# A change to a kernel

A Trainium2 kernel in raw Bass. Each change is traced through the code before it is run; then its result is given, and at the end why.

## The inputs

From the reference program:

~~~python
D_MODEL = 1024
BATCH = 1
SEQ = 512
DEPTH = 1
D_MIX = D_MODEL
D_RG = D_MIX // 2
D_SC = D_MIX - D_RG
RG_HEADS = 8
RG_HEAD_DIM = D_RG // RG_HEADS
RG_CONV = 4
RG_C = 8.0
SC_GROUPS = 8
SC_CONV = 3
D_IN_PROJ = 2 * D_RG + 3 * D_SC
N_GROUPS = 4
EXPERTS_PER_GROUP = 8
N_EXPERTS = N_GROUPS * EXPERTS_PER_GROUP
TOP_K = 2
D_EXPERT = D_MODEL // 4
LN_EPS = 1e-5
DEEPNORM_ALPHA = (2 * DEPTH) ** 0.25
DEEPNORM_BETA = (8 * DEPTH) ** -0.25
kernel_name = "hymba_rglru_shortconv_hmoe_deepnorm"
_drawn_inputs = setup_inputs
def setup_inputs(seed: int = 0) -> dict:
    key = jax.random.key(seed)
    ks = jax.random.split(key, 24)
    f32 = jnp.float32
    nrm = lambda k, shape, scale: jax.random.normal(k, shape, f32) * scale
    x = jax.random.normal(ks[0], (BATCH, SEQ, D_MODEL), f32)
    w_in = nrm(ks[1], (D_MODEL, D_IN_PROJ), D_MODEL ** -0.5)
    rg_conv_w = nrm(ks[2], (RG_CONV, D_RG), RG_CONV ** -0.5)
    rg_conv_b = nrm(ks[3], (D_RG,), 0.02)
    rg_gate_a_w = nrm(ks[4], (RG_HEADS, RG_HEAD_DIM, RG_HEAD_DIM), RG_HEAD_DIM ** -0.5)
    rg_gate_a_b = nrm(ks[5], (D_RG,), 0.02)
    rg_gate_x_w = nrm(ks[6], (RG_HEADS, RG_HEAD_DIM, RG_HEAD_DIM), RG_HEAD_DIM ** -0.5)
    rg_gate_x_b = nrm(ks[7], (D_RG,), 0.02)
    u = jax.random.uniform(ks[8], (D_RG,), f32, 0.9, 0.999)
    sq = u ** (1.0 / RG_C)
    rg_lambda = jnp.log(sq) - jnp.log1p(-sq)
    sc_conv_w = nrm(ks[9], (SC_CONV, D_SC), SC_CONV ** -0.5)
    w_out = nrm(ks[10], (D_MIX, D_MODEL), D_MIX ** -0.5) * DEEPNORM_BETA
    ln1_g = 1.0 + nrm(ks[11], (D_MODEL,), 0.02)
    ln1_b = nrm(ks[12], (D_MODEL,), 0.02)
    router_group_w = nrm(ks[13], (D_MODEL, N_GROUPS), D_MODEL ** -0.5)
    router_group_b = nrm(ks[14], (N_GROUPS,), 0.01)
    router_expert_w = nrm(ks[15], (D_MODEL, N_EXPERTS), D_MODEL ** -0.5)
    router_expert_b = nrm(ks[16], (N_EXPERTS,), 0.01)
    exp_w_gate = nrm(ks[17], (N_EXPERTS, D_MODEL, D_EXPERT), D_MODEL ** -0.5)
    exp_w_up = nrm(ks[18], (N_EXPERTS, D_MODEL, D_EXPERT), D_MODEL ** -0.5)
    exp_w_down = nrm(ks[19], (N_EXPERTS, D_EXPERT, D_MODEL), D_EXPERT ** -0.5) * DEEPNORM_BETA
    ln2_g = 1.0 + nrm(ks[20], (D_MODEL,), 0.02)
    ln2_b = nrm(ks[21], (D_MODEL,), 0.02)
    return {"x": x, "w_in": w_in, "rg_conv_w": rg_conv_w, "rg_conv_b": rg_conv_b,
            "rg_gate_a_w": rg_gate_a_w, "rg_gate_a_b": rg_gate_a_b,
            "rg_gate_x_w": rg_gate_x_w, "rg_gate_x_b": rg_gate_x_b,
            "rg_lambda": rg_lambda, "sc_conv_w": sc_conv_w, "w_out": w_out,
            "ln1_g": ln1_g, "ln1_b": ln1_b,
            "router_group_w": router_group_w, "router_group_b": router_group_b,
            "router_expert_w": router_expert_w, "router_expert_b": router_expert_b,
            "exp_w_gate": exp_w_gate, "exp_w_up": exp_w_up, "exp_w_down": exp_w_down,
            "ln2_g": ln2_g, "ln2_b": ln2_b}
def setup_inputs(seed=0):
    import zlib
    import numpy as np
    out = dict(_drawn_inputs(seed))
    spreads = {}
    factors = {'rg_gate_a_b': 36.758,
     'rg_gate_x_b': 35.302,
     'router_group_b': 18.269,
     'router_expert_b': 8.0,
     'ln2_g': 8.72,
     'ln2_b': 8.116}
    for name, (base, spread) in spreads.items():
        noise = np.random.default_rng([zlib.crc32(name.encode()), seed]).standard_normal(out[name].shape)
        drawn = base * np.exp(spread * noise) if base else spread * noise
        out[name] = __import__('jax').numpy.asarray(drawn.astype(out[name].dtype))
    for name, factor in factors.items():
        out[name] = (out[name] * factor).astype(out[name].dtype)
    return out
~~~

## The kernel

This version passes the check below. Parts that the changes do not touch are left out, as marked.

~~~python
from contextlib import ExitStack
import concourse.bass as bass
from concourse import mybir
F32 = mybir.dt.float32
F32R = mybir.dt.float32r
BF16 = mybir.dt.bfloat16
F16 = mybir.dt.float16
U32 = mybir.dt.uint32
I32 = mybir.dt.int32
ALU = mybir.AluOpType
ACT = mybir.ActivationFunctionType
AX = mybir.AxisListType.X
P = 128
BLOCK = 64
RING = 6
FIRST = RING + 1
TOP_K = 2
RG_C = 8.0
LN_EPS = 1e-5
ALPHA = 2.0 ** 0.25
FAR = 1e30
RNE = 12582912.0
NO_ROW = 4096.0
WARM_UP_START = 20
WARM_UP_COUNTS = 30
WARM_UP_FIRST = 8
LOG_TERMS = 9
def hybrid_moe_layer(
    nc, x, w_in, rg_conv_w, rg_conv_b, rg_gate_a_w, rg_gate_a_b, rg_gate_x_w, rg_gate_x_b,
    rg_lambda, sc_conv_w, w_out, ln1_g, ln1_b, router_group_w, router_group_b,
    router_expert_w, router_expert_b, exp_w_gate, exp_w_up, exp_w_down, ln2_g, ln2_b, out,
):
    _, T, D = x.shape
    RG_TAPS, D_RG = rg_conv_w.shape
    SC_TAPS, D_SC = sc_conv_w.shape
    N_GROUPS = router_group_w.shape[1]
    N_EXP, _, F = exp_w_gate.shape
    PER_GROUP = N_EXP // N_GROUPS
    NR = N_GROUPS + N_EXP
    TT = T // P
    KT = D // P
    CT = D_RG // P
    H = D // 2
    CHUNK = 2048
    WCOLS = CHUNK // KT
    N_IN = 5 * D_RG // WCOLS
    N_OUT = D * D // P // CHUNK
    N_CHUNKS = N_IN + N_OUT
    HL = 3
    PER_BLOCK = D_RG // WCOLS
    MAX_OVER = TOP_K * T // BLOCK
    ITEMS = N_EXP + MAX_OVER
    assert T == 512 and D == 1024 and D_RG == D_SC == 512 and F == 256 and N_OUT == 4
    PARAMS = RG_TAPS + 4 + SC_TAPS
    P_RGW, P_RGB, P_AB, P_XB, P_LAM, P_SCW = 0, RG_TAPS, RG_TAPS + 1, RG_TAPS + 2, RG_TAPS + 3, RG_TAPS + 4
    with ExitStack() as ctx:
        base = -(-nc.sbuf_base // 64) * 64
        place = [base]
        def at(name, shape, dt, offset):
            return nc.alloc_sbuf_tensor_at(name, shape, dt, offset=offset)
        def sb(name, shape, dt=F32):
            n = 4 if dt != BF16 else 2
            for s in shape[1:]:
                n *= s
            t = at(name, shape, dt, place[0])
            place[0] += -(-n // 32) * 32
            return t
# ... lines 68 to 98 left out
        x_rows = sb("x_rows", [P, ITEMS], U32)
        y_rows = sb("y_rows", [P, ITEMS], U32)
# ... lines 101 to 118 left out
        half_no_row = iota_f[:, 116:117]
        first_place = place[0]
        xres = sb("xres", [P, TT, D])
# ... lines 122 to 126 left out
        xTg = [sb(f"xTg{b}", [P, 4, P]) for b in range(2)]
# ... lines 128 to 136 left out
        SLOT = 24576
# ... lines 138 to 147 left out
        PAD = RG_TAPS - 1
# ... lines 149 to 172 left out
        def y_cols(lo, k, skip):
            c = skip + (lo * KT + k) * P
            return slice(c, c + P)
        def y_tiles(lo, k):
            return y_first[:, :, y_cols(lo, k, 4096)], y_rest[:, y_cols(lo, k, 0)]
        def y_tile(lo, k, t):
            return y_first[:, t, y_cols(lo, k, 4096)] if t < Y3 else y_rest[:, y_cols(lo, k, 0)]
        def by_tiles(src):
            return src[:, 0:Y3 * P].rearrange("p (t n) -> p t n", t=Y3), src[:, Y3 * P:]
# ... lines 182 to 192 left out
        xg = [at(f"xg{b}", [P, H], F32, spare + 2048 * b) for b in range(RING)]
        ys += [at(f"ys{b}", [P, H], F32, spare + 2048 * (RING + b - 4)) for b in range(4, RING)]
        NP = TOP_K * TT
# ... lines 196 to 201 left out
        hot_slot = at("hot_slot", [P, NP, BLOCK], F16, route + 3584)
        hot_x = at("hot_x", [P, NP, N_EXP], F16, route + 5632)
        hot_y = at("hot_y", [P, NP, N_EXP], F16, route + 6656)
# ... lines 205 to 207 left out
        hot_first = at("hot_first", [P, TT, BLOCK], F32, route + 2048)
# ... lines 209 to 211 left out
        DVE_ADDED = 1
        def z_of(t, h):
            return pair_y[t][1][:, h * H:(h + 1) * H] if t < DVE_ADDED else psum[2 * t + h][:, :]
        h1_rows = nc.dram_tensor("h1_rows", (2 * T, H), F32, kind="Internal").ap()
        y_pairs = nc.dram_tensor("y_pairs", (2 * TOP_K * T, H), F32, kind="Internal").ap()
        psum = [ctx.enter_context(nc.psum_tensor(f"bank{b}", [P, 512], F32)) for b in range(8)]
        def sem(name):
            return ctx.enter_context(nc.semaphore(name))
# ... lines 220 to 270 left out
        chosen_ready = sem("chosen_ready")
        counted = sem("counted")
        hot_ready = sem("hot_ready")
        over_hot_ready = sem("over_hot_ready")
        first_hot = sem("first_hot")
        first_summed = sem("first_summed")
        first_half_copied = sem("first_half_copied")
        table_summed = sem("table_summed")
        over_summed = sem("over_summed")
        rows_ready = sem("rows_ready")
        gdiff_ready = sem("gdiff_ready")
        gexp_ready = sem("gexp_ready")
        weights_ready = sem("weights_ready")
        dve = sem("dve_chain")
        act_chain = sem("act_chain")
        xg_zero = sem("xg_zero")
        hid_zero = sem("hid_zero")
        x_gathered = [sem(f"x_gathered{b}") for b in range(RING)]
        y_scattered = [sem(f"y_scattered{b}") for b in range(RING)]
        over_x = sem("over_x")
        over_y = sem("over_y")
        xg_turned = sem("xg_turned")
        xTg_ready = sem("xTg_ready")
        gu_summed = sem("gu_summed")
        gated_ready = sem("gated_ready")
# ... lines 296 to 316 left out
        BLOCK_ORDER = (0, 1, 3, 4, 2)
        def w_in_chunk(c):
            col = BLOCK_ORDER[c // PER_BLOCK] * D_RG + c % PER_BLOCK * WCOLS
            return w_in[:, col:col + WCOLS].rearrange("(k p) n -> p k n", p=P)
        def w_out_chunk(c):
            h, kh = divmod(c - N_IN, 2)
            return w_out[kh * 512:(kh + 1) * 512, h * 512:(h + 1) * 512].rearrange("(k p) n -> p k n", p=P)
        def chunks_used(eng, n):
            if n <= N_IN:
                eng.wait_ge(projected, 2 * n)
            elif n == N_IN + 1:
                eng.wait_ge(out_half, 1)
            else:
                eng.wait_ge(mixed, TT)
        def static(i):
            return isinstance(i, int)
        def gu_of(w, e):
            w = w[e:e + 1] if static(e) else w[bass.ds(e, 1)]
            return w.rearrange("a (h p j) f -> p (a h) (j f)", h=2, p=P)
        def dn_of(e):
            w = exp_w_down[e:e + 1] if static(e) else exp_w_down[bass.ds(e, 1)]
            return w.rearrange("a (p j) d -> p (a j d)", p=P)
        def gu_place(s, which):
            return wgu[s][:, which, :, :].rearrange("p (h j) f -> p h (j f)", h=2)
        def slot_of(q):
            return q if q < FIRST else (q - 1) % RING
        def loads_of(q, r):
            return r + (1 if q < FIRST else (q - 1) // RING + 1)
        def rounds(engine, body):
            head, turns = FIRST + 1, (N_EXP - 1 - (FIRST + 1)) // RING
            for q in range(head):
                body(q, 0)
            with engine.Fori(0, turns) as r:
                for u in range(RING):
                    body(head + u, r)
            for q in range(head + turns * RING, N_EXP):
                body(q, 0)
        def overflow(engine, body):
            n = engine.value_load(n_over[0:1, 0:1], min_val=0, max_val=MAX_OVER)
            with engine.If(n > 0):
                with engine.Fori(0, n) as j:
                    body(j)
        def before(q, r):
            return r * 16 + 16 * (q // RING) if not static(r) else 16 * (r + q // RING)
        def mains(b):
            return 16 * len(range(b, N_EXP, RING))
        def gathered(q, r):
            return before(q, r) + (0 if q % RING == 0 else 16)
        def wait_free(eng, done, i, lag):
            if not static(i) or i >= lag:
                eng.wait_ge(done, i + 1 - lag)
        block = ctx.enter_context(nc.Block())
        @block.sync
        def _(sp_):
            def load_x(h):
                sp_.dma_start(xres[:, :, h * H:(h + 1) * H], x_rows_dram[:, h * H:(h + 1) * H].rearrange("(t p) d -> p t d", p=P)).then_inc(x_in[h], 16)
            def load_first(h):
                ks = slice(h * KT // 2, (h + 1) * KT // 2)
                sp_.dma_start(raw[0][:, :].rearrange("p (k n) -> p k n", k=KT)[:, ks, :], w_in_chunk(0)[:, ks, :]).then_inc(raw_first[h], 16)
# ... lines 376 to 385 left out
            def load_gu(e, s, done):
                sp_.dma_start(gu_place(s, 0), gu_of(exp_w_gate, e)).then_inc(done, 16)
                sp_.dma_start(gu_place(s, 1), gu_of(exp_w_up, e)).then_inc(done, 16)
            def load_dn(e, s, done):
                sp_.dma_start(wdn[s][:, :, :].rearrange("p j d -> p (j d)"), dn_of(e)).then_inc(done, 16)
# ... lines 391 to 410 left out
            sp_.wait_ge(h1_stored, 16 * TT)
            sp_.wait_ge(first_summed, 2)
            load_gu(RING, RING, gu_in[RING])
            def refill(q, r):
                i = q + r * RING
                done = i - RING + (0 if static(r) and q < FIRST + RING else 1)
                s = slot_of(q)
                sp_.wait_ge(gu_summed, done)
                load_gu(i, s, gu_in[s])
                sp_.wait_ge(dn_summed, done)
                load_dn(i, s, dn_in[s])
# ... lines 422 to 432 left out
            def load_over(j):
                e = sp_.value_load(over_exp_i[0:1, bass.ds(j, 1)], min_val=0, max_val=N_EXP - 1)
                sp_.wait_ge(dn_summed, j + N_EXP)
                load_gu(e, 0, gu_in[0])
                load_dn(e, 0, dn_in[0])
            overflow(sp_, load_over)
            sp_.wait_ge(y_scattered[(N_EXP - 4) % RING], mains((N_EXP - 4) % RING))
            sp_.dma_start(ln2g[:, :], row(ln2_g).to_broadcast([P, D])).then_inc(ln2_in, 16)
            sp_.dma_start(ln2b[:, :], row(ln2_b).to_broadcast([P, D])).then_inc(ln2_in, 16)
            n = sp_.value_load(n_over[0:1, 0:1], min_val=0, max_val=MAX_OVER)
            sp_.wait_ge(y_scattered[0], 16 * n + mains(0))
            for i in range(N_EXP - RING, N_EXP):
                if i % RING:
                    sp_.wait_ge(y_scattered[i % RING], mains(i % RING))
            for t in range(TT):
                for k in range(TOP_K):
# ... lines 449 to 454 left out
            for h in range(2):
                sp_.wait_ge(out_ready, TT + h)
                cols = slice(h * H, (h + 1) * H)
                sp_.dma_start(out_rows[(TT - 1) * P:, cols], pair_y[TT - 1][1][:, cols]).then_inc(out_stored, 16)
            sp_.wait_ge(out_stored, 16 * (TT + 1))
        @block.gpsimd
        def _(pool):
# ... lines 462 to 468 left out
            pool.iota(iota_i[:, 4:4 + N_EXP], pattern=[[-1, N_EXP]], base=N_EXP, channel_multiplier=0).then_inc(const_pool, 1)
            pool.iota(iota_i[:, 36:36 + BLOCK], pattern=[[1, BLOCK]], base=0, channel_multiplier=0).then_inc(const_pool, 1)
            for k in range(TOP_K):
                pool.iota(iota_i[:, 100 + TT * k:100 + TT * (k + 1)], pattern=[[2 * P, TT]], base=-int(NO_ROW), channel_multiplier=2).then_inc(const_pool, 1)
# ... lines 473 to 495 left out
            pool.wait_ge(y_ready, CT)
            for j in range(CT):
                pool.memset(sc_pad[j][:, 0:SC_TAPS - 1], 0.0).then_inc(pads_zero, 1)
            for t in range(TT):
                if t == TT - 1:
                    pool.wait_ge(mixed, 2 * TT)
                    for b in range(RING):
                        pool.memset(xg[b][:, :], 0.0).then_inc(xg_zero, 1)
                pool.wait_ge(h1_ready, 2 * t + 2)
                pool.dma_start(h1_rows[2 * t * P:2 * (t + 1) * P, :].rearrange("(p a) h -> p (a h)", a=2), xres[:, t, :]).then_inc(h1_stored, 16)
            pool.wait_ge(routed, TT)
            for b in range(2):
                pool.memset(hid[b][:, :], 0.0).then_inc(hid_zero, 1)
            pool.wait_ge(xg_zero, RING)
            pool.wait_ge(h1_stored, 16 * TT)
            pool.wait_ge(rows_ready, 1)
            def gather(b, rows):
                pool.indirect_dma_start(out=xg[b][:, :], out_offset=None, in_=h1_rows,
                                        in_offset=bass.IndirectOffsetOnAxis(ap=rows, axis=0),
                                        bounds_check=2 * T - 1, oob_is_err=False).then_inc(x_gathered[b], 16)
            def scatter(b, rows):
                pool.indirect_dma_start(out=y_pairs, out_offset=bass.IndirectOffsetOnAxis(ap=rows, axis=0),
                                        in_=ys[b][:, :], in_offset=None,
                                        bounds_check=2 * TOP_K * T - 1, oob_is_err=False).then_inc(y_scattered[b], 16)
            for i in range(1, RING + 1):
                gather(i % RING, x_rows[:, i:i + 1])
            SCATTER_LAG = 2
            for i in range(N_EXP + SCATTER_LAG):
                if 1 <= i and i + RING < N_EXP:
                    pool.wait_ge(xg_turned, i)
                    gather(i % RING, x_rows[:, i + RING:i + RING + 1])
                done = i - SCATTER_LAG
                if done == 0:
                    pool.wait_ge(rows_ready, 2)
                if done >= 0:
                    pool.wait_ge(y_copied, done + 1)
                    scatter(done % RING, y_rows[:, done:done + 1])
            def over_rows(j):
                i, n = j + N_EXP, j * 5
                pool.wait_ge(rows_ready, 4)
                pool.wait_ge(pool_chain, n + 1)
                pool.tensor_tensor(held[:, :], held[:, :], held[:, :], ALU.mult).then_inc(pool_chain, 1)
                pool.tensor_copy(x_row_now[:, :], x_rows[:, bass.ds(i, 1)]).then_inc(pool_chain, 1)
                pool.tensor_copy(y_row_now[:, :], y_rows[:, bass.ds(i, 1)]).then_inc(pool_chain, 1)
                pool.wait_ge(pool_chain, n + 4)
                pool.wait_ge(xg_turned, i - 1)
                pool.tensor_tensor(held[:, :], held[:, :], held[:, :], ALU.mult).then_inc(pool_chain, 1)
                gather(0, x_row_now[:, :])
                pool.wait_ge(pool_chain, n + 5)
                pool.wait_ge(y_copied, i + 1)
                pool.tensor_tensor(held[:, :], held[:, :], held[:, :], ALU.mult).then_inc(pool_chain, 1)
                scatter(0, y_row_now[:, :])
                pool.wait_ge(y_scattered[0], 16 * j + 16 + mains(0))
                pool.wait_ge(pool_chain, n + 6)
            overflow(pool, over_rows)
# ... lines 551 to 558 left out
        def _(act):
# ... lines 560 to 562 left out
            def first_cols(t, h):
                return t[:, h * CHUNK // 2:(h + 1) * CHUNK // 2]
            def split_hi_first(h):
                act.wait_ge(raw_first[h], 16)
                act.activation(first_cols(w_hi[0], h), first_cols(raw[0], h), ACT.Copy).then_inc((w_hi_first, w_hi_ready)[h], 1)
            def split_hi(c):
                act.wait_ge(raw_in[c % 2], 16 * (c // 2 + c % 2))
                if c == N_CHUNKS - 1:
                    act.wait_ge(w_lo_ready, c)
                elif c >= HL:
                    chunks_used(act, c - HL + 1)
                act.activation(w_hi[c][:, :], raw[c % 2][:, :], ACT.Copy).then_inc(w_hi_ready, 1)
# ... lines 575 to 581 left out
            def evacuate(c, func, dst):
                for n in range(2):
                    act.wait_ge(projected, 2 * c + n + 1)
                    act.activation(dst[2 * (c % 2) + n], psum[(2 * c + n) % 4][:, :], func).then_inc(act_evacuated, 1)
            def y_split_hi(k, src):
                act.wait_ge(y_ready, k + 1)
                dst, parts = y_tiles(0, k), by_tiles(src)
                act.activation(dst[0], parts[0], ACT.Copy)
                act.activation(dst[1], parts[1], ACT.Copy).then_inc(y_hi_ready, 1)
# ... lines 591 to 629 left out
            def copy_h1T(t):
                for n in range(2):
                    act.wait_ge(h1_turned, 2 * t + n + 1)
                    if t >= 2:
                        act.wait_ge(logits_summed, t - 1)
                    act.activation(h1T[t % 2][:, 4 * n:4 * n + 4, :], psum[4 + 2 * (t % 2) + n][:, :], ACT.Copy).then_inc(h1T_ready, 1)
# ... lines 636 to 643 left out
            act.activation(vexp[:, :], vdiff[:, :], ACT.Exp).then_inc(gexp_ready, 1)
            def gate(i, b, lag):
                act.wait_ge(gu_summed, i + 1)
                wait_free(act, hid_ready, i, lag)
                act.activation(gated[b][:, :], psum[2 + b][0:BLOCK, 0:F], ACT.Silu).then_inc(gated_ready, 1)
            def copy_y(i, b, yb, scattered):
                act.wait_ge(dn_summed, i + 1)
                if not static(scattered) or scattered > 0:
                    act.wait_ge(y_scattered[yb], scattered)
                act.activation(ys[yb][:, :], psum[6 + b][:, :], ACT.Copy).then_inc(y_copied, 1)
            def copy_main_y(q, r):
                copy_y(q + r * RING, q % 2, q % RING, before(q, r))
            def act_item(q, r):
                if q == N_EXP - 1:
                    copy_main_y(q - 1, r)
                gate(q + r * RING, q % 2, 2)
                if 1 <= q < N_EXP - 1:
                    copy_main_y(q - 1, r)
            rounds(act, act_item)
            copy_main_y(N_EXP - 1, 0)
            def act_over(j):
                gate(j + N_EXP, 0, 1)
                copy_y(j + N_EXP, 0, 0, 16 * j + mains(0))
# ... lines 667 to 680 left out
        def _(pe):
            def keep_busy(bank, n):
                for _ in range(n):
                    pe.transpose(bank[:, 0:P], ident[:, :], ident[:, :])
            pe.wait_ge(ident_done, 2)
            keep_busy(psum[7], WARM_UP_START)
            def turn_x_columns(h):
                pe.wait_ge(x_in[h], 16)
                for k in range(h * KT // 2, (h + 1) * KT // 2):
                    for t in range(TT):
                        mm = pe.transpose(psum[k][:, t * P:(t + 1) * P], xres[:, t, k * P:(k + 1) * P], ident[:, :])
                    mm.then_inc(x_turned, 1)
            turn_x_columns(0)
            def products(dst, a_hi, a_lo, b_hi, b_lo, start, stop):
                pe.matmul(dst, a_hi, b_hi, start=start, stop=False)
                pe.matmul(dst, a_hi, b_lo, start=False, stop=False)
                return pe.matmul(dst, a_lo, b_hi, start=False, stop=stop)
# ... lines 698 to 745 left out
            def out_products(c, t, first, last):
                hi, lo = (w[c][:, :].rearrange("p (k n) -> p k n", k=4) for w in (w_hi, w_lo))
                kh = (c - N_IN) % 2
                bank = psum[(4 if c - N_IN < 2 else 0) + t]
                for k in range(4):
                    mm = products(bank[:, :], y_tile(0, 4 * kh + k, t), y_tile(1, 4 * kh + k, t), hi[:, k, :], lo[:, k, :],
                                  first and k == 0, last and k == 3)
                return mm
# ... lines 754 to 768 left out
            def turn_h1(t):
                if t >= 2:
                    pe.wait_ge(h1T_ready, 2 * (t - 1))
                for n in range(2):
                    pe.wait_ge(h1_ready, 2 * t + n + 1)
                    for k in range(4):
                        mm = pe.transpose(psum[4 + 2 * (t % 2) + n][:, k * P:(k + 1) * P], xres[:, t, (4 * n + k) * P:(4 * n + k + 1) * P], ident[:, :])
                    mm.then_inc(h1_turned, 1)
            def router(t):
                if t == 0:
                    pe.wait_ge(router_in, 16 * 4)
                pe.wait_ge(h1T_ready, 2 * t + 2)
                for k in range(KT):
                    for q in range(2):
                        toks = slice(64 * q, 64 * q + 64)
                        mm = pe.matmul(psum[t][toks, 0:NR], h1T[t % 2][:, k, toks], wr[:, k, :], start=k == 0, stop=k == KT - 1)
                mm.then_inc(logits_summed, 1)
# ... lines 786 to 796 left out
            router(TT - 1)
            keep_busy(psum[7], WARM_UP_COUNTS)
            pe.wait_ge(chosen_ready, 1)
            for t in range(TT + 1):
                dst = psum[0][:, t * N_EXP:(t + 1) * N_EXP]
                for q in range(min(t, TT)):
                    mm = pe.matmul(dst, ones[:, :], chosen_b[:, q, :], start=q == 0, stop=t == TT and q == TT - 1)
                if t < TT:
                    mm = pe.matmul(dst, tri[:, :], chosen_b[:, t, :], start=t == 0, stop=True)
            mm.then_inc(counted, 1)
            keep_busy(psum[7], WARM_UP_FIRST)
            def sum_rows(bank, slots, hots):
                for n in range(NP):
                    for half in range(2):
                        mm = pe.matmul(psum[bank][half * BLOCK:(half + 1) * BLOCK, 0:hots.shape[2]], slots[:, n, :], hots[:, n, :],
                                       start=n == 0, stop=n == NP - 1)
                return mm
            def take_first(js):
                for j in js:
                    for h in range(2):
                        for t in range(TT):
                            feats = xres[:, t, h * H:(h + 1) * H].rearrange("p (m j) -> p j m", j=4)[:, j, :]
                            mm = pe.matmul(psum[4 + j // 2][:, j * P + h * BLOCK:j * P + (h + 1) * BLOCK], feats, hot_first[:, t, :],
                                           start=t == 0, stop=t == TT - 1)
                mm.then_inc(first_summed, 1)
            pe.wait_ge(first_hot, TT)
            take_first((0, 1))
            pe.wait_ge(hot_ready, 2)
            sum_rows(1, hot_slot, hot_x).then_inc(table_summed, 1)
            take_first((2, 3))
            pe.wait_ge(hot_ready, 3)
            sum_rows(6, hot_slot, hot_y).then_inc(table_summed, 1)
            def turn_x(i, b, g, lag, gathered):
                pe.wait_ge(x_gathered[g], gathered)
                wait_free(pe, xTg_ready, i, lag)
                for j in range(4):
                    rows = xg[g][:, :].rearrange("p (m j) -> p j m", j=4)[:, j, :]
                    mm = pe.transpose(psum[b][:, j * P:(j + 1) * P], rows, ident[:, :])
                mm.then_inc(xg_turned, 1)
            def gate_up(i, s, b, lag, loads):
                pe.wait_ge(gu_in[s], 32 * loads)
                pe.wait_ge(xTg_ready, i + 1)
                wait_free(pe, hid_ready, i, lag)
                for k in range(KT):
                    h, j = divmod(k, 4)
                    for which in range(2):
                        mm = pe.matmul(psum[2 + b][BLOCK * which:BLOCK * which + BLOCK, 0:F],
                                       xTg[b][:, j, h * BLOCK:(h + 1) * BLOCK], wgu[s][:, which, k, :],
                                       start=k == 0, stop=k == KT - 1)
                mm.then_inc(gu_summed, 1)
            def turn_hid(i, b, lag):
                pe.wait_ge(hid_ready, i + 1)
                wait_free(pe, hidT_ready, i, lag)
                for j in range(2):
                    cols = hid[b][:, :].rearrange("p (m j) -> p j m", j=2)[:, j, :]
                    mm = pe.transpose(psum[4 + b][:, j * P:(j + 1) * P], cols, ident[:, :])
                mm.then_inc(hid_turned, 1)
            def down(i, s, b, lag, loads):
                pe.wait_ge(dn_in[s], 16 * loads)
                pe.wait_ge(hidT_ready, i + 1)
                wait_free(pe, y_copied, i, lag)
                for j in range(2):
                    for n in range(2):
                        mm = pe.matmul(psum[6 + b][BLOCK * n:BLOCK * n + BLOCK, :], hidT[b][:, j, :],
                                       wdn[s][:, j, n * H:(n + 1) * H], start=j == 0, stop=j == 1)
                mm.then_inc(dn_summed, 1)
            def turn_main_x(q, r):
                turn_x(q + r * RING, q % 2, q % RING, 2, gathered(q, r))
            def main_down(q, r):
                down(q + r * RING, slot_of(q), q % 2, 2, loads_of(q, r))
            def pe_item(q, r):
                if q > 0 and (not static(r) or q + 1 < N_EXP):
                    turn_main_x(q + 1, r)
                if q == N_EXP - 1:
                    main_down(q - 1, r)
                gate_up(q + r * RING, slot_of(q), q % 2, 2, loads_of(q, r))
                if q == 0:
                    turn_main_x(1, 0)
                    pe.wait_ge(over_hot_ready, 2)
                    sum_rows(3, over_slot, over_x_hot).then_inc(over_summed, 1)
                    sum_rows(7, over_slot, over_y_hot).then_inc(over_summed, 1)
                if 1 <= q < N_EXP - 1:
                    main_down(q - 1, r)
                turn_hid(q + r * RING, q % 2, 2)
            pe.wait_ge(first_half_copied, 1)
            rounds(pe, pe_item)
            main_down(N_EXP - 1, 0)
            def pe_over(j):
                i, loads = j + N_EXP, j + 1 + sum(slot_of(q) == 0 for q in range(N_EXP))
                turn_x(i, 0, 0, 1, 16 * j + mains(0))
                gate_up(i, 0, 0, 1, loads)
                turn_hid(i, 0, 1)
                down(i, 0, 0, 1, loads)
            overflow(pe, pe_over)
            n = pe.value_load(n_over[0:1, 0:1], min_val=0, max_val=MAX_OVER)
            pe.wait_ge(y_copied, n + N_EXP)
# ... lines 893 to 908 left out
        def _(dve_):
            v = dve_
            chain = [0]
            def link(ins):
                chain[0] += 1
                ins.then_inc(dve, 1)
                v.wait_ge(dve, chain[0])
            def split_lo(c):
                v.wait_ge(w_hi_ready, c + 1)
                v.tensor_tensor(w_lo[c][:, :], raw[c % 2][:, :], w_hi[c][:, :], ALU.subtract).then_inc(w_lo_ready, 1)
            def step(ins):
                chain[0] += 1
                ins.then_inc(dve, 1)
            def before_last():
                v.wait_ge(dve, chain[0] - 1)
            def split_lo_first(h):
                cols = slice(h * CHUNK // 2, (h + 1) * CHUNK // 2)
                v.wait_ge((w_hi_first, w_hi_ready)[h], 1)
                v.tensor_tensor(w_lo[0][:, cols], raw[0][:, cols], w_hi[0][:, cols], ALU.subtract).then_inc((w_lo_first, w_lo_ready)[h], 1)
            for k in range(KT):
                if k == KT // 2:
# ... lines 930 to 951 left out
            link(v.tensor_scalar(nc8[:, :], tmp, RG_C, None, ALU.mult))
            v.tensor_scalar(c8[:, :], tmp, -RG_C, None, ALU.mult).then_inc(c8_ready, 1)
            def taps(dst, src, j, first, n, bias, done=None):
                w = lambda i: par[:, j, first + i:first + i + 1]
                if bias is None:
                    link(v.tensor_scalar(dst, src(n - 1), w(n - 1), None, ALU.mult))
                else:
                    link(v.tensor_scalar(dst, src(n - 1), w(n - 1), bias, ALU.mult, ALU.add))
                for i in range(n - 1):
                    ins = v.scalar_tensor_tensor(out=dst, in0=src(i), scalar=w(i), in1=dst, op0=ALU.mult, op1=ALU.add)
                    if i == n - 2 and done is not None:
                        ins.then_inc(done, 1)
                    else:
                        link(ins)
            def rg_conv(j):
                v.wait_ge(act_evacuated, j + 1)
                v.wait_ge(pads_zero, j + 1)
                taps(conv[j][:, 0:T], lambda i: rg_pad[j][:, i:i + T], j, P_RGW, RG_TAPS, par[:, j, P_RGB:P_RGB + 1], xc_ready)
            def drive(j):
                a, u, m = gr[j][:, :], gi[j][:, :], conv[j][:, 0:T]
                v.wait_ge(decay_in, j + 1)
                link(v.tensor_tensor(u, u, m, ALU.mult))
                link(v.tensor_tensor(m, a, a, ALU.mult))
                v.scalar_tensor_tensor(out=m, in0=m, scalar=1.0, in1=th[j], op0=ALU.add, op1=ALU.mult).then_inc(drive_sq, 1)
            def recurrence(j):
                a, u, m = gr[j][:, :], gi[j][:, :], conv[j][:, 0:T]
                v.wait_ge(drive_root, j + 1)
                link(v.tensor_tensor(u, u, m, ALU.mult))
                link(v.tensor_tensor_scan(m, a, u, 0.0, ALU.mult, ALU.add))
                v.tensor_tensor(th[j], m, gelu_g[:, j, :], ALU.mult).then_inc(y_ready, 1)
            def short_conv(j):
                v.wait_ge(projected, 12 + j + 1)
                v.wait_ge(act_evacuated, 8 + j + 1)
                v.wait_ge(pads_zero, CT + j + 1)
                v.tensor_tensor(sc_pad[j][:, SC_TAPS - 1:SC_TAPS - 1 + T], psum[j % 4][:, :], sc_c[j][:, :], ALU.mult).then_inc(dve_evacuated, 1)
                v.wait_ge(dve_evacuated, j + 1)
                taps(sc_conv[j][:, :], lambda i: sc_pad[j][:, i:i + T], j, P_SCW, SC_TAPS, None)
            def y_short(j):
                v.wait_ge(projected, 16 + j + 1)
                v.tensor_tensor(y_sc[j][:, :], psum[j % 4][:, :], sc_conv[j][:, :], ALU.mult).then_inc(y_ready, 1)
            def y_split_lo(k, src):
                v.wait_ge(y_hi_ready, k + 1)
                hi, dst, parts = y_tiles(0, k), y_tiles(1, k), by_tiles(src)
                v.tensor_tensor(dst[0], parts[0], hi[0], ALU.subtract)
                v.tensor_tensor(dst[1], parts[1], hi[1], ALU.subtract).then_inc(y_lo_ready, 1)
# ... lines 997 to 1019 left out
            def residual(n):
                h, t = divmod(n, TT)
                part = xres[:, t, h * H:(h + 1) * H]
                v.wait_ge(mixed, n + 1)
                link(v.scalar_tensor_tensor(out=part, in0=part, scalar=ALPHA, in1=psum[(4, 0)[h] + t][:, :], op0=ALU.mult, op1=ALU.add))
                link(v.bn_stats(stats[:, t, h, :], part))
            def take_moments(t, var_done):
                link(v.bn_aggr(moments[:, t, :], stats[:, t, :, :]))
                v.tensor_scalar(rstd[:, t:t + 1], moments[:, t, 1:2], LN_EPS, None, ALU.add).then_inc(var_done, 1)
            def take_logits(t):
                v.wait_ge(logits_summed, t + 1)
                v.tensor_tensor(logits[:, t, :], psum[t][:, 0:NR], rbias[:, :], ALU.add).then_inc(routed, 1)
# ... lines 1032 to 1054 left out
            HALVES = [slice(0, TT // 2), slice(TT // 2, TT)]
            by_group = lambda ap: ap.rearrange("p t (g n) -> p t g n", g=N_GROUPS)
            def in_halves(instruction):
                for ts in HALVES:
                    before_last()
                    step(instruction(ts))
            def first_max(values, top, key, key_top, hot, key_down, n):
                in_halves(lambda ts: v.tensor_reduce(top[:, ts], values[:, ts, :], AX, ALU.max))
                in_halves(lambda ts: v.tensor_tensor(key[:, ts, :], values[:, ts, :], over_n(top[:, ts], n), ALU.is_equal))
                in_halves(lambda ts: v.tensor_tensor(key[:, ts, :], key[:, ts, :], down_of(key_down, n), ALU.mult))
                in_halves(lambda ts: v.tensor_reduce(key_top[:, ts], key[:, ts, :], AX, ALU.max))
                in_halves(lambda ts: v.tensor_tensor(hot[:, ts, :], key[:, ts, :], over_n(key_top[:, ts], n), ALU.is_equal))
# ... lines 1067 to 1085 left out
            for t in range(TT):
                v.scalar_tensor_tensor(out=hot_first[:, t, :], in0=up_slot, scalar=psum[0][:, t * N_EXP:t * N_EXP + 1],
                                       in1=chosen_b[:, t, 0:1].to_broadcast([P, BLOCK]), op0=ALU.is_equal, op1=ALU.mult).then_inc(first_hot, 1)
            link(v.tensor_tensor(prod[:, :, :, :], counts, chosen[:, :, :, :], ALU.mult))
            link(v.tensor_reduce(rank[:, :], pairs(prod[:, :, :, :]), AX, ALU.add))
            v.tensor_tensor(hot_slot[:, :, :], up_slot.unsqueeze(1).to_broadcast([P, NP, BLOCK]), per_pair(rank[:, :], BLOCK), ALU.is_equal).then_inc(hot_ready, 1)
            v.tensor_tensor(hot_y[:, :, :], pairs(chosen[:, :, :, :]), per_pair(y_place, N_EXP), ALU.mult).then_inc(hot_ready, 1)
            def copy_first(js):
                v.wait_ge(first_summed, js.stop // 2)
                return v.tensor_copy(xTg[0][:, js, :], psum[4 + js.start // 2][:, :].rearrange("p (j m) -> p j m", j=4)[:, js, :])
            copy_first(slice(0, 2)).then_inc(first_half_copied, 1)
            down_half = (BLOCK - 1) / (2.0 * BLOCK)
            step(v.tensor_scalar(extra[:, :], totals, 1.0 / BLOCK, -1.0 / BLOCK - down_half, ALU.mult, ALU.add))
            step(v.tensor_scalar(blk[:, :], rank[:, :], 1.0 / BLOCK, -down_half, ALU.mult, ALU.add))
            before_last()
            step(v.tensor_scalar(extra[:, :], extra[:, :], RNE, -RNE, ALU.add, ALU.add))
            before_last()
            step(v.tensor_scalar(blk[:, :], blk[:, :], RNE, -RNE, ALU.add, ALU.add))
            v.wait_ge(table_summed, 1)
            v.tensor_scalar(x_rows[:, 0:N_EXP], psum[1][:, 0:N_EXP], half_no_row, None, ALU.add).then_inc(rows_ready, 1)
            copy_first(slice(2, 4)).then_inc(xTg_ready, 1)
            v.wait_ge(table_summed, 2)
            v.tensor_scalar(y_rows[:, 0:N_EXP], psum[6][:, 0:N_EXP], half_no_row, None, ALU.add).then_inc(rows_ready, 1)
            v.wait_ge(dve, chain[0])
            step(v.tensor_scalar(extra[:, :], extra[:, :], 0.0, None, ALU.max))
            step(v.scalar_tensor_tensor(out=slot[:, :], in0=blk[:, :], scalar=-float(BLOCK), in1=rank[:, :], op0=ALU.mult, op1=ALU.add))
            before_last()
            link(v.tensor_tensor_scan(extra_sum[:, :], extra[:, :], zeros[:, :], 0.0, ALU.add, ALU.add))
            link(v.tensor_tensor(extra_base[:, :], extra_sum[:, :], extra[:, :], ALU.subtract))
# ... lines 1115 to 1118 left out
            def find_over():
                link(v.tensor_tensor(over_match[:, :, :], up_slot[:, 1:1 + MAX_OVER].unsqueeze(1).to_broadcast([P, NP, MAX_OVER]),
                                     per_pair(item[:, :], MAX_OVER), ALU.is_equal))
                v.tensor_tensor(over_slot[:, :, :], up_slot.unsqueeze(1).to_broadcast([P, NP, BLOCK]), per_pair(slot[:, :], BLOCK), ALU.is_equal)
                v.tensor_tensor(over_x_hot[:, :, :], over_match[:, :, :], per_pair(x_place, MAX_OVER), ALU.mult).then_inc(over_hot_ready, 1)
                v.tensor_tensor(over_y_hot[:, :, :], over_match[:, :, :], per_pair(y_place, MAX_OVER), ALU.mult).then_inc(over_hot_ready, 1)
                link(v.tensor_copy(n_over[:, :], extra_sum[0:1, N_EXP - 1:N_EXP]))
                link(v.tensor_tensor(over_cmp[:, :, :], extra_sum[0:1, :].unsqueeze(1).to_broadcast([1, MAX_OVER, N_EXP]),
                                     up_slot[0:1, 0:MAX_OVER].unsqueeze(2).to_broadcast([1, MAX_OVER, N_EXP]), ALU.is_le))
                link(v.tensor_reduce(over_exp[:, :], over_cmp[:, :, :], AX, ALU.add))
                link(v.tensor_copy(over_exp_i[:, :], over_exp[:, :]))
            def take_over():
                v.wait_ge(over_summed, 1)
                v.tensor_scalar(x_rows[:, N_EXP:ITEMS], psum[3][:, 0:MAX_OVER], half_no_row, None, ALU.add).then_inc(rows_ready, 1)
                v.wait_ge(over_summed, 2)
                v.tensor_scalar(y_rows[:, N_EXP:ITEMS], psum[7][:, 0:MAX_OVER], half_no_row, None, ALU.add).then_inc(rows_ready, 1)
            def take_weights():
                v.wait_ge(gexp_ready, 2)
                link(v.tensor_reduce(gsum[:, :], gexp[:, :, :], AX, ALU.add))
                link(v.tensor_scalar(wsum[:, :], vexp[:, :], 1.0, None, ALU.add))
                link(v.tensor_tensor(wsum[:, :], wsum[:, :], gsum[:, :], ALU.mult))
                link(v.reciprocal(weight[:, 0, :], wsum[:, :]))
                v.tensor_tensor(weight[:, 1, :], weight[:, 0, :], vexp[:, :], ALU.mult).then_inc(weights_ready, 1)
            def copy_xT(i, b, lag):
                v.wait_ge(xg_turned, i)
                wait_free(v, gu_summed, i, lag)
                v.tensor_copy(xTg[b][:, :, :], psum[b][:, :].rearrange("p (j m) -> p j m", j=4)).then_inc(xTg_ready, 1)
            def make_hid(i, b, lag):
                v.wait_ge(gated_ready, i + 1)
                wait_free(v, hid_turned, i, lag)
                v.tensor_tensor(hid[b][0:BLOCK, :], gated[b][:, :], psum[2 + b][BLOCK:2 * BLOCK, 0:F], ALU.mult).then_inc(hid_ready, 1)
            def copy_hidT(i, b, lag):
                v.wait_ge(hid_turned, i + 1)
                wait_free(v, dn_summed, i, lag)
                v.tensor_copy(hidT[b][:, :, :], psum[4 + b][:, 0:2 * P].rearrange("p (j m) -> p j m", j=2)[:, :, 0:BLOCK]).then_inc(hidT_ready, 1)
            def dve_item(q, r):
                i = q + r * RING
                if q == 0:
                    find_over()
                if q == 1:
                    take_weights()
                if not static(r) or q + 1 < N_EXP:
                    copy_xT(i + 1, (q + 1) % 2, 2)
                if q == 0:
                    take_over()
                make_hid(i, q % 2, 2)
                copy_hidT(i, q % 2, 2)
            v.wait_ge(hid_zero, 2)
            rounds(v, dve_item)
            def dve_over(j):
                i = j + N_EXP
                copy_xT(i, 0, 1)
                make_hid(i, 0, 1)
                copy_hidT(i, 0, 1)
            overflow(v, dve_over)
            v.wait_ge(ln2_in, 32)
            for t in range(TT):
# ... lines 1176 to 1186 left out
                link(v.bn_aggr(moments[:, t, :], stats[:, t, :, :]))
                v.tensor_scalar(rstd[:, t:t + 1], moments[:, t, 1:2], LN_EPS, None, ALU.add).then_inc(var2_ready, 1)
                halves = (0, 1) if t == TT - 1 else (1,)
                for h in halves:
# ... lines 1191 to 1202 left out
_INS = ["x", "w_in", "rg_conv_w", "rg_conv_b", "rg_gate_a_w", "rg_gate_a_b", "rg_gate_x_w", "rg_gate_x_b",
        "rg_lambda", "sc_conv_w", "w_out", "ln1_g", "ln1_b", "router_group_w", "router_group_b",
        "router_expert_w", "router_expert_b", "exp_w_gate", "exp_w_up", "exp_w_down", "ln2_g", "ln2_b"]
def kernel(**inputs):
# ... lines 1207 to 1212 left out
    for name in _INS:
        a = _np.ascontiguousarray(inputs[name])
        arrays[f"in_{name}"] = a
        args.append(nc.dram_tensor(f"in_{name}", a.shape, _mybir.dt.from_np(a.dtype), kind="ExternalInput").ap())
    shape = tuple(inputs["x"].shape)
    args.append(nc.dram_tensor("out_0", shape, _mybir.dt.float32, kind="ExternalOutput").ap())
# ... lines 1219 to 1222 left out
~~~

## The check

Each version is built for the chip and then run in the instruction-level simulator with its race detector on. The run must end, and the outputs must be finite and agree with the reference within bounds. A version can fail by a data race, a semaphore race, a deadlock, NaN or inf, wrong values, a read of memory that it has not written, or a refusal by the build. The simulator fills memory that was never written with NaN and refuses most reads of bytes that still belong to an earlier tile.

## Change 1, to the kernel above

~~~diff
--- before.py
+++ after.py
@@ -24,6 +24,7 @@
 WARM_UP_START = 20
 WARM_UP_COUNTS = 30
 WARM_UP_FIRST = 8
+WARM_UP_EXPERTS = 4
 LOG_TERMS = 9
 def hybrid_moe_layer(
     nc, x, w_in, rg_conv_w, rg_conv_b, rg_gate_a_w, rg_gate_a_b, rg_gate_x_w, rg_gate_x_b,
@@ -274,7 +275,7 @@
         over_hot_ready = sem("over_hot_ready")
         first_hot = sem("first_hot")
         first_summed = sem("first_summed")
-        first_half_copied = sem("first_half_copied")
+        first_copied = sem("first_copied")
         table_summed = sem("table_summed")
         over_summed = sem("over_summed")
         rows_ready = sem("rows_ready")
@@ -499,14 +500,14 @@
             for t in range(TT):
                 if t == TT - 1:
                     pool.wait_ge(mixed, 2 * TT)
-                    for b in range(RING):
+                    for b in range(1, RING):
                         pool.memset(xg[b][:, :], 0.0).then_inc(xg_zero, 1)
                 pool.wait_ge(h1_ready, 2 * t + 2)
                 pool.dma_start(h1_rows[2 * t * P:2 * (t + 1) * P, :].rearrange("(p a) h -> p (a h)", a=2), xres[:, t, :]).then_inc(h1_stored, 16)
             pool.wait_ge(routed, TT)
             for b in range(2):
                 pool.memset(hid[b][:, :], 0.0).then_inc(hid_zero, 1)
-            pool.wait_ge(xg_zero, RING)
+            pool.wait_ge(xg_zero, RING - 1)
             pool.wait_ge(h1_stored, 16 * TT)
             pool.wait_ge(rows_ready, 1)
             def gather(b, rows):
@@ -517,12 +518,12 @@
                 pool.indirect_dma_start(out=y_pairs, out_offset=bass.IndirectOffsetOnAxis(ap=rows, axis=0),
                                         in_=ys[b][:, :], in_offset=None,
                                         bounds_check=2 * TOP_K * T - 1, oob_is_err=False).then_inc(y_scattered[b], 16)
-            for i in range(1, RING + 1):
-                gather(i % RING, x_rows[:, i:i + 1])
+            for i in range(1, RING):
+                gather(i, x_rows[:, i:i + 1])
             SCATTER_LAG = 2
             for i in range(N_EXP + SCATTER_LAG):
-                if 1 <= i and i + RING < N_EXP:
-                    pool.wait_ge(xg_turned, i)
+                if i + RING < N_EXP:
+                    pool.wait_ge(xg_turned, i + 1)
                     gather(i % RING, x_rows[:, i + RING:i + RING + 1])
                 done = i - SCATTER_LAG
                 if done == 0:
@@ -538,7 +539,7 @@
                 pool.tensor_copy(x_row_now[:, :], x_rows[:, bass.ds(i, 1)]).then_inc(pool_chain, 1)
                 pool.tensor_copy(y_row_now[:, :], y_rows[:, bass.ds(i, 1)]).then_inc(pool_chain, 1)
                 pool.wait_ge(pool_chain, n + 4)
-                pool.wait_ge(xg_turned, i - 1)
+                pool.wait_ge(xg_turned, i)
                 pool.tensor_tensor(held[:, :], held[:, :], held[:, :], ALU.mult).then_inc(pool_chain, 1)
                 gather(0, x_row_now[:, :])
                 pool.wait_ge(pool_chain, n + 5)
@@ -811,23 +812,22 @@
                         mm = pe.matmul(psum[bank][half * BLOCK:(half + 1) * BLOCK, 0:hots.shape[2]], slots[:, n, :], hots[:, n, :],
                                        start=n == 0, stop=n == NP - 1)
                 return mm
-            def take_first(js):
-                for j in js:
+            def take_first(n):
+                cols = slice(n * F, (n + 1) * F)
+                for t in range(TT):
                     for h in range(2):
-                        for t in range(TT):
-                            feats = xres[:, t, h * H:(h + 1) * H].rearrange("p (m j) -> p j m", j=4)[:, j, :]
-                            mm = pe.matmul(psum[4 + j // 2][:, j * P + h * BLOCK:j * P + (h + 1) * BLOCK], feats, hot_first[:, t, :],
-                                           start=t == 0, stop=t == TT - 1)
+                        mm = pe.matmul(psum[4 + n][h * BLOCK:(h + 1) * BLOCK, 0:F], hot_first[:, t, :],
+                                       xres[:, t, h * H:(h + 1) * H][:, cols], start=t == 0, stop=t == TT - 1)
                 mm.then_inc(first_summed, 1)
             pe.wait_ge(first_hot, TT)
-            take_first((0, 1))
+            take_first(0)
+            take_first(1)
             pe.wait_ge(hot_ready, 2)
             sum_rows(1, hot_slot, hot_x).then_inc(table_summed, 1)
-            take_first((2, 3))
             pe.wait_ge(hot_ready, 3)
-            sum_rows(6, hot_slot, hot_y).then_inc(table_summed, 1)
-            def turn_x(i, b, g, lag, gathered):
-                pe.wait_ge(x_gathered[g], gathered)
+            sum_rows(2, hot_slot, hot_y).then_inc(table_summed, 1)
+            def turn_x(i, b, g, lag, filled, count):
+                pe.wait_ge(filled, count)
                 wait_free(pe, xTg_ready, i, lag)
                 for j in range(4):
                     rows = xg[g][:, :].rearrange("p (m j) -> p j m", j=4)[:, j, :]
@@ -861,7 +861,7 @@
                                        wdn[s][:, j, n * H:(n + 1) * H], start=j == 0, stop=j == 1)
                 mm.then_inc(dn_summed, 1)
             def turn_main_x(q, r):
-                turn_x(q + r * RING, q % 2, q % RING, 2, gathered(q, r))
+                turn_x(q + r * RING, q % 2, q % RING, 2, x_gathered[q % RING], gathered(q, r))
             def main_down(q, r):
                 down(q + r * RING, slot_of(q), q % 2, 2, loads_of(q, r))
             def pe_item(q, r):
@@ -878,12 +878,13 @@
                 if 1 <= q < N_EXP - 1:
                     main_down(q - 1, r)
                 turn_hid(q + r * RING, q % 2, 2)
-            pe.wait_ge(first_half_copied, 1)
+            keep_busy(psum[7], WARM_UP_EXPERTS)
+            turn_x(0, 0, 0, 2, first_copied, 2)
             rounds(pe, pe_item)
             main_down(N_EXP - 1, 0)
             def pe_over(j):
                 i, loads = j + N_EXP, j + 1 + sum(slot_of(q) == 0 for q in range(N_EXP))
-                turn_x(i, 0, 0, 1, 16 * j + mains(0))
+                turn_x(i, 0, 0, 1, x_gathered[0], 16 * j + mains(0))
                 gate_up(i, 0, 0, 1, loads)
                 turn_hid(i, 0, 1)
                 down(i, 0, 0, 1, loads)
@@ -1090,10 +1091,15 @@
             link(v.tensor_reduce(rank[:, :], pairs(prod[:, :, :, :]), AX, ALU.add))
             v.tensor_tensor(hot_slot[:, :, :], up_slot.unsqueeze(1).to_broadcast([P, NP, BLOCK]), per_pair(rank[:, :], BLOCK), ALU.is_equal).then_inc(hot_ready, 1)
             v.tensor_tensor(hot_y[:, :, :], pairs(chosen[:, :, :, :]), per_pair(y_place, N_EXP), ALU.mult).then_inc(hot_ready, 1)
-            def copy_first(js):
-                v.wait_ge(first_summed, js.stop // 2)
-                return v.tensor_copy(xTg[0][:, js, :], psum[4 + js.start // 2][:, :].rearrange("p (j m) -> p j m", j=4)[:, js, :])
-            copy_first(slice(0, 2)).then_inc(first_half_copied, 1)
+            for n in range(2):
+                v.wait_ge(first_summed, n + 1)
+                v.tensor_copy(xg[0][:, n * F:(n + 1) * F], psum[4 + n][:, 0:F]).then_inc(first_copied, 1)
+            v.wait_ge(table_summed, 1)
+            v.tensor_scalar(x_rows[:, 0:N_EXP], psum[1][:, 0:N_EXP], half_no_row, None, ALU.add).then_inc(rows_ready, 1)
+            def copy_xT(i, b, lag):
+                v.wait_ge(xg_turned, i + 1)
+                wait_free(v, gu_summed, i, lag)
+                v.tensor_copy(xTg[b][:, :, :], psum[b][:, :].rearrange("p (j m) -> p j m", j=4)).then_inc(xTg_ready, 1)
             down_half = (BLOCK - 1) / (2.0 * BLOCK)
             step(v.tensor_scalar(extra[:, :], totals, 1.0 / BLOCK, -1.0 / BLOCK - down_half, ALU.mult, ALU.add))
             step(v.tensor_scalar(blk[:, :], rank[:, :], 1.0 / BLOCK, -down_half, ALU.mult, ALU.add))
@@ -1101,11 +1107,10 @@
             step(v.tensor_scalar(extra[:, :], extra[:, :], RNE, -RNE, ALU.add, ALU.add))
             before_last()
             step(v.tensor_scalar(blk[:, :], blk[:, :], RNE, -RNE, ALU.add, ALU.add))
-            v.wait_ge(table_summed, 1)
-            v.tensor_scalar(x_rows[:, 0:N_EXP], psum[1][:, 0:N_EXP], half_no_row, None, ALU.add).then_inc(rows_ready, 1)
-            copy_first(slice(2, 4)).then_inc(xTg_ready, 1)
+            v.wait_ge(hid_zero, 2)
+            copy_xT(0, 0, 2)
             v.wait_ge(table_summed, 2)
-            v.tensor_scalar(y_rows[:, 0:N_EXP], psum[6][:, 0:N_EXP], half_no_row, None, ALU.add).then_inc(rows_ready, 1)
+            v.tensor_scalar(y_rows[:, 0:N_EXP], psum[2][:, 0:N_EXP], half_no_row, None, ALU.add).then_inc(rows_ready, 1)
             v.wait_ge(dve, chain[0])
             step(v.tensor_scalar(extra[:, :], extra[:, :], 0.0, None, ALU.max))
             step(v.scalar_tensor_tensor(out=slot[:, :], in0=blk[:, :], scalar=-float(BLOCK), in1=rank[:, :], op0=ALU.mult, op1=ALU.add))
@@ -1139,10 +1144,6 @@
                 link(v.tensor_tensor(wsum[:, :], wsum[:, :], gsum[:, :], ALU.mult))
                 link(v.reciprocal(weight[:, 0, :], wsum[:, :]))
                 v.tensor_tensor(weight[:, 1, :], weight[:, 0, :], vexp[:, :], ALU.mult).then_inc(weights_ready, 1)
-            def copy_xT(i, b, lag):
-                v.wait_ge(xg_turned, i)
-                wait_free(v, gu_summed, i, lag)
-                v.tensor_copy(xTg[b][:, :, :], psum[b][:, :].rearrange("p (j m) -> p j m", j=4)).then_inc(xTg_ready, 1)
             def make_hid(i, b, lag):
                 v.wait_ge(gated_ready, i + 1)
                 wait_free(v, hid_turned, i, lag)
@@ -1163,7 +1164,6 @@
                     take_over()
                 make_hid(i, q % 2, 2)
                 copy_hidT(i, q % 2, 2)
-            v.wait_ge(hid_zero, 2)
             rounds(v, dve_item)
             def dve_over(j):
                 i = j + N_EXP
~~~

### Trace

1. The hunks, in order.
 - Constant `WARM_UP_EXPERTS = 4`.
 - Semaphore `first_half_copied` becomes `first_copied`.
 - Pool: `xg[0]` is no longer zeroed, and the `xg_zero` wait becomes RING - 1.
 - Pool: gathers up front are i = 1..5. The loop gathers from i = 0 on `xg_turned >= i + 1`, and the overflow waits `xg_turned >= i`.
 - PE: `take_first` swaps operands and writes rows of banks 4 and 5, columns 0:256. The y table moves from bank 6 to bank 2.
 - PE: `turn_x` takes its semaphore as an argument, and `turn_x(0, ...)` is added after `keep_busy(psum[7], 4)`.
 - DVE: two copies from banks 4 and 5 into `xg[0]`. The `x_rows` write is moved up, `copy_xT` is defined earlier with `xg_turned >= i + 1`, and `copy_xT(0, 0, 2)` replaces the second half copy. The `hid_zero` wait is moved up, and `y_rows` reads bank 2.

2. Names. `first_copied` is declared, incremented twice on DVE, and awaited at 2 on PE. No printed line still uses `first_half_copied`. `F` is the expert width 256, so `cols` is 0:256 or 256:512 of H = 512. The two ranges cover `xg[0]` exactly.

3. Does the new `take_first` give the rows that a gather would?
 - Stationary `hot_first[:, t, :]` is 128 tokens by 64 slots; moving is 128 tokens by 256 features. The output is 64 x 256 at partitions 0 or 64, which fits one bank.
 - Row h*64 + slot holds half h of the chosen token. `h1_rows` stores two half-rows per token, and `sum_rows` fills both 64-row halves of the table.
 - Then `turn_x` puts feature (m, j) of half h at `xTg[0][m, j, h*64 + slot]`, which is what `gate_up` slices. The layout agrees.

4. For t = 0..3, `take_first` alternates h = 0 and h = 1 in one bank with both groups open. The Trainium skill's PSUM page states that `first_mm` clears only the quadrants written. Partitions 0-63 and 64-127 share none, so neither start clears the other's bits.

5. Is `xg[0]` fully written without its memset? The DVE copies write all 128 partitions and all 512 columns, and empty slots get sums of zeros. The earlier bytes at that place are guarded for Pool by `mixed >= 2*TT`; DVE's own `residual` waits `mixed` up to 8 before these copies. PE reads after `first_copied >= 2`. That closes.

6. Turn counts. `turn_x(0)` makes `xg_turned` 1, and item i makes it i + 1.
 - `copy_xT(i)` waits i + 1.
 - Pool trip i = 0 waits 1, then gathers item 6 into buffer 0. A middle trip, i = 10, waits 11 and gathers item 16 into buffer 4, after turn 10 has read it. The last, i = 25, waits 26 and gathers item 31 into buffer 1.
 - Overflow j = 0 has i = 32 and waits 32, so all the main turns are done.

7. Gather counts. Item 6 on buffer 0: `before(6, 0)` = 16, and `gathered` adds nothing when q % 6 is 0. The first increment of `x_gathered[0]` is still item 6's. Item 7 on buffer 1 needs 16 + 16 = 32, after items 1 and 7. The counts hold.

8. Is there a cycle?
 - DVE's `copy_xT(0)` needs `xg_turned` 1. PE reaches that after both tables, which need `hot_ready` 3, and after `first_copied` 2.
 - `hot_ready` at 3 comes from increments that precede the copies on DVE: two printed, the rest in left-out lines.
 - `hid_zero` comes from Pool after `routed`, before Pool waits on `rows_ready`. `rows_ready` 1 now precedes this stretch.
 - No cycle closes.

9. Bank 2 for the y table: who used it before, and who uses it next? Before, `router(2)` wrote it and `take_logits(2)` read it. The routing that leads to `chosen_ready` follows that read on DVE, and PE waits on `chosen_ready`. The earlier side gives no fault.

10. The next user is `gate_up(0, 0, 0, 2, ...)`. It writes `psum[2 + b][BLOCK * which:..., 0:F]` with b = 0: bank 2, columns 0:256, partitions 0-127. The reader is `v.tensor_scalar(y_rows[:, 0:N_EXP], psum[2][:, 0:N_EXP], ...)`: bank 2, columns 0:32, all partitions. The bytes overlap. What orders the read before that write?
 - PE's waits in `gate_up(0)` are `gu_in[0] >= 32` and `xTg_ready >= 1`. `wait_free(pe, hid_ready, 0, 2)` emits nothing, since i = 0 is static and below the lag.
 - `xTg_ready` 1 is incremented by `copy_xT(0, 0, 2)`.
 - On DVE the order is `copy_xT(0, 0, 2)`, then `v.wait_ge(table_summed, 2)`, then the `y_rows` read. The read comes after the increment that releases PE.
 - `table_summed` 2 was incremented before `turn_x(0)` on PE, so DVE does not stall there. It does not hold PE back either.

11. Could `gu_in[0]` supply the order? Its first load is in left-out sync lines. For that, the sync queue would have to wait for a DVE event after the `y_rows` read. The printed sync line after those waits only `first_summed >= 2` before loading slot RING, an event earlier than this read. `pe_item(0, 0)` calls `gate_up` first: the q = 0 trip does not turn item 1 before it. PE's next wait reached only through later DVE work is `over_hot_ready`, after `gate_up(0)`.

12. The passing version put this table in bank 6, whose next writer is `down(0)`. That waits for `hidT_ready` 1, which DVE posts after the `y_rows` read. Bank 2 has no such link. So the read and PE's overwriting matmul are unordered accesses to the same bytes. The Trainium skill's PSUM page also makes a TensorE write with a VectorE read in the same bank and quadrant a collision.

13. Bank 0 raises a second question. `turn_x(0)` writes `psum[0][:, 0:512]` once `first_copied` is 2. DVE's later `extra` instruction reads `totals`, whose definition is left out. If that is columns 128:160 of bank 0, where `counted` places the last block, it is a second unordered pair. The verdict does not need it.

14. `keep_busy(psum[7], 4)` writes bank 7 before `sum_rows(7, ...)` on the same in-order engine. Its ACT readers finished before `router(TT - 1)`, which waits `h1T_ready >= 8`. No fault there.

15. Forecast: counts, layouts and termination hold. The y table in bank 2 can be overwritten by `gate_up(0)` while DVE has yet to read it, because `xTg_ready` 1 is posted before that read. Wrong scatter rows could follow from a lost table, but the race detector should report the unordered pair first.

Verdict before the run: it fails with a data race (chance of passing: 4 in 100).

### Result

The version failed with a data race.

~~~text
PsumBankConflict: PSUM bank conflict (core 0): PE WRITE(bank0) and the earlier DVE READ(bank0) both use PSUM bank 0, partitions 0-31, and nothing orders them: the earlier instruction is DVE instruction #214 and engine PE is only synchronized with DVE instructions through #212.
Prior Instruction I-3653 : DVE TensorScalarPtr out=[dt.float32@extra_72_set:[[32, 128], [1, 32]]] in=[dt.float32@bank0_set+128:[[512, 128], [1, 32]], 0.015625, -0.5078125] op0=AluOpType.mult reverse0=False op1=AluOpType.add reverse1=False apply_transpose=False is_tensor_scalar_addr=False is_scalar_tensor_tensor=False is_tensor_tensor_scan=False negate_second_output=False  update:S[dve_chain]++1
Current Instruction I-2319 :  PE Matmult wait:S[first_copied]>=2 out=[dt.float32@bank0_set:[[512, 128], [1, 128]]] in=[dt.float32@ident_49_set:[[128, 128], [1, 128]], dt.float32@xg0_192_set:[[512, 128], [4, 128]]] start_tensor_calc=True stop_tensor_calc=True is_transpose=True tile_size=(128, 128) tile_position=(0, 0) 
~~~

## Trying a fix

Step 13's pair: #214 reads `totals` at bank 0, offset 128, factors 0.015625 and -0.5078125; `turn_x(0)` knows DVE only through #212, the second `first_copied` copy. That read must precede the copies. Step 10's bank 2 pair stays open, so `y_rows` must precede `copy_xT(0, 0, 2)`.

~~~diff
--- before.py
+++ after.py
@@ -1092,4 +1092,6 @@
             v.tensor_tensor(hot_slot[:, :, :], up_slot.unsqueeze(1).to_broadcast([P, NP, BLOCK]), per_pair(rank[:, :], BLOCK), ALU.is_equal).then_inc(hot_ready, 1)
             v.tensor_tensor(hot_y[:, :, :], pairs(chosen[:, :, :, :]), per_pair(y_place, N_EXP), ALU.mult).then_inc(hot_ready, 1)
+            down_half = (BLOCK - 1) / (2.0 * BLOCK)
+            step(v.tensor_scalar(extra[:, :], totals, 1.0 / BLOCK, -1.0 / BLOCK - down_half, ALU.mult, ALU.add))
             for n in range(2):
                 v.wait_ge(first_summed, n + 1)
@@ -1101,6 +1103,4 @@
                 wait_free(v, gu_summed, i, lag)
                 v.tensor_copy(xTg[b][:, :, :], psum[b][:, :].rearrange("p (j m) -> p j m", j=4)).then_inc(xTg_ready, 1)
-            down_half = (BLOCK - 1) / (2.0 * BLOCK)
-            step(v.tensor_scalar(extra[:, :], totals, 1.0 / BLOCK, -1.0 / BLOCK - down_half, ALU.mult, ALU.add))
             step(v.tensor_scalar(blk[:, :], rank[:, :], 1.0 / BLOCK, -down_half, ALU.mult, ALU.add))
             before_last()
@@ -1108,8 +1108,8 @@
             before_last()
             step(v.tensor_scalar(blk[:, :], blk[:, :], RNE, -RNE, ALU.add, ALU.add))
+            v.wait_ge(table_summed, 2)
+            v.tensor_scalar(y_rows[:, 0:N_EXP], psum[2][:, 0:N_EXP], half_no_row, None, ALU.add).then_inc(rows_ready, 1)
             v.wait_ge(hid_zero, 2)
             copy_xT(0, 0, 2)
-            v.wait_ge(table_summed, 2)
-            v.tensor_scalar(y_rows[:, 0:N_EXP], psum[2][:, 0:N_EXP], half_no_row, None, ALU.add).then_inc(rows_ready, 1)
             v.wait_ge(dve, chain[0])
             step(v.tensor_scalar(extra[:, :], extra[:, :], 0.0, None, ALU.max))
~~~

`first_copied` 2 now follows the `totals` read, and `xTg_ready` 1 follows the `y_rows` read, so PE's waits cover both banks. The `dve` chain keeps its order and counts. Waiting for `table_summed` 2 earlier closes no cycle, because PE posts it after `hot_ready` 3 and before `turn_x(0)`. The remaining risk is an overlap in left-out placements, such as earlier users of `xg[0]`; a pass is likely. Chance of passing: 88 in 100.

The patched version passed the check.

The run confirms that both pairs are gone together; the hunk for bank 2 was not run alone, and the patched version was not run on a chip. The patch cures the fault: on DVE the copies now follow the `totals` read, and `copy_xT(0, 0, 2)` follows the `y_rows` read. The earlier wait for `table_summed` 2 adds no new dependence to `copy_xT(0, 0, 2)`, which already waits for `xg_turned` 1, posted by PE after it. "Must precede the copies" is too strict: preceding the second copy's increment suffices. "`y_rows` must precede" holds only while the table stays in bank 2 and no other wait holds `gate_up(0)` behind that read.

## Why change 1 failed

By the Trainium skill's PSUM page, a TensorE write and a VectorE read of one bank and quadrant at once collide. Before the change item 0 needed no turn: bank 0's next printed PE writer was item 2's turn, held by `xTg_ready` 1, posted after the `totals` read. A chip that overlapped them would get an error and, mostly, wrong reads; the transpose of `j` = 1, into columns 128:256, also overwrites `totals`.

The trace in hindsight. The forecast of a data race was right, but the decisive pair was another: the trace rested on bank 2 in steps 10 to 12, while the message names bank 0, which step 13 raised as a second question, with the definition of `totals` left out, and set aside as not needed for the verdict. Step 13's guess of columns 128:160 was right. Step 15 is false in "should report the unordered pair first", meant of bank 2: bank 0 was met first. In step 11, "waits only" leaves out the printed wait on `h1_stored`, which does not depend on the `y_rows` read either. The bank 2 pair stands by the printed order, though no run shows it; the patched version does not have it. The failing run does not test the counts of steps 6 and 7; the patched version keeps those counts and ends.

To carry over. When a change adds a PE write to a PSUM bank or moves the increment that releases it, list every read or write by other engines of that bank's earlier contents in the quadrants written, through named views such as `totals` too, and check that each is ordered before the PE write, for example by preceding an increment that PE waits for.
